# A change to a kernel

A Trainium2 kernel in raw Bass. Each change is traced through the code before it is run; then its result is given, and at the end why.

## The inputs

From the reference program:

~~~python
D_MODEL = 1024
BATCH = 1
SEQ = 1024
DEPTH = 1
DEC_BATCH = 8
DEC_SEQ = 4
PAST_LEN = 4096
PAGE_SIZE = 128
N_META = 16
MIX_WIDTH = D_MODEL
GLA_HEADS = 4
GLA_DV = MIX_WIDTH // 2 // GLA_HEADS
GLA_DK = GLA_DV // 2
GLA_GATE_RANK = 16
GLA_TAU = 16.0
GLA_CHUNK = 64
MLA_HEADS = 8
MLA_DV = MIX_WIDTH // 2 // MLA_HEADS
MLA_NOPE = 64
MLA_ROPE = 32
MLA_Q_LORA = 384
MLA_KV_LORA = 256
MLA_SCALE = (MLA_NOPE + MLA_ROPE) ** -0.5
ROPE_BASE = 10000.0
Q_BLOCK = 128
D_FF = 2816
CONV_W = 3
DN_ALPHA = (2.0 * DEPTH) ** 0.25
DN_BETA = (8.0 * DEPTH) ** -0.25
NORM_EPS = 1e-5
NEG_INF = -1e30
IN_SIZES = (GLA_HEADS * GLA_DK, GLA_HEADS * GLA_DK, GLA_HEADS * GLA_DV, GLA_HEADS * GLA_DV,
            GLA_GATE_RANK, MLA_Q_LORA, MLA_KV_LORA, MLA_ROPE)
IN_OFFSETS = tuple(int(o) for o in np.cumsum(IN_SIZES)[:-1])
IN_COLS = int(sum(IN_SIZES))
V_START = 2 * GLA_HEADS * GLA_DK
V_END = V_START + GLA_HEADS * GLA_DV
kernel_name = 'hymba_gla_mla_deepnorm_step'
~~~

The reference program's inputs, by name, type and shape:

~~~text
x_prompt: float32 [1, 1024, 1024]
x_sample: float32 [8, 4, 1024]
cache_ckv: float32 [320, 128, 256]
cache_krope: float32 [320, 128, 32]
page_table: int32 [8, 32]
state_gla: float32 [8, 4, 64, 128]
state_conv: float32 [8, 2, 2816]
meta_tokens: float32 [16, 1024]
ln_emb_g: float32 [1024]
ln_emb_b: float32 [1024]
w_in: float32 [1024, 2224]
w_gate_up: float32 [16, 256]
b_gate: float32 [256]
gla_norm_g: float32 [128]
mla_q_norm_g: float32 [384]
mla_kv_norm_g: float32 [256]
w_uq: float32 [384, 768]
w_uk: float32 [256, 512]
w_uv: float32 [256, 512]
w_o: float32 [1024, 1024]
ln1_g: float32 [1024]
ln1_b: float32 [1024]
w_ffn_in: float32 [1024, 5632]
conv_w: float32 [3, 2816]
conv_b: float32 [2816]
w_down: float32 [2816, 1024]
ln2_g: float32 [1024]
ln2_b: float32 [1024]
~~~

## The kernel

This version passes the check below. Parts that the changes do not touch are left out, as marked.

~~~python
from contextlib import ExitStack
import numpy as np
import concourse.bass as bass
from concourse import mybir
ALU = mybir.AluOpType
ACT = mybir.ActivationFunctionType
AX = mybir.AxisListType
F32 = mybir.dt.float32
F32R = mybir.dt.float32r
I32 = mybir.dt.int32
P = 128
D = 1024
KC = D // P
SEQ = 1024
N_META = 16
DEC_B, DEC_T = 8, 4
NS = DEC_B * DEC_T
T = NS + N_META + SEQ
ROWS0 = NS + N_META
NT = 1 + SEQ // P
# ... lines 21 to 23 left out
GH, GK, GV, RANK = 4, 64, 128, 16
TAU = 16.0
CH = 64
MH, NOPE, ROPE, VD = 8, 64, 32, 64
QD = NOPE + ROPE
QL, KVL = 384, 256
MLA_SCALE = QD ** -0.5
DFF = 2816
FC = DFF // P
ALPHA = 2.0 ** 0.25
EPS = 1e-5
NEG = -1e30
ZT = RANK + QL + KVL + ROPE
Z_A, Z_Q, Z_C, Z_R = 0, RANK, RANK + QL, RANK + QL + KVL
W_Q, W_K, W_V, W_G, W_TAIL = 0, 256, 512, 1024, 1536
NB = ((0, 358), (358, 358), (716, 356))
def col0(i):
    return 0 if i == 0 else ROWS0 + P * (i - 1)
def rows(i):
    return ROWS0 if i == 0 else P
C_ID, C_COS, C_SIN, C_CM, C_SN, C_SEG = 0, 128, 272, 416, 544, 608
C_N = 624
V_ROWS = {"q_norm": 0, "b_gate": 3, "gla_norm": 5, "conv_w": 6, "conv_b": 72}
V_N = 94
def shape_constants():
# ... lines 49 to 69 left out
    g = np.zeros((P, 2 * P), np.int32)
    seg = np.array([t // DEC_T if t < NS else DEC_B for t in range(ROWS0)])
    g[:ROWS0, :ROWS0] = (seg[:, None] == seg[None, :]) & (np.arange(ROWS0)[:, None] <= np.arange(ROWS0)[None, :])
# ... lines 73 to 79 stand in the diff
        limit = 229344 - base
        def at(name, shape, off, dt=F32):
            n = int(np.prod(shape[1:])) * 4
            assert off + n <= limit, (name, off, n, limit)
            return nc.alloc_sbuf_tensor_at(name, list(shape), dt, offset=base + off)
        def sem(name):
            return ctx.enter_context(nc.semaphore(name))
        ps = ctx.enter_context(nc.psum_tensor("ps", [P, 8, 512], F32))
        consts = at("consts", [P, C_N], 0)
# ... lines 89 to 97 left out
        E0 = 14688
        ident = consts[:, C_ID:C_ID + P]
# ... lines 100 to 111 left out
        zt = at("zt", [P, NT, ZT], O_ZT)
        qlat = at("qlat", [P, 2, DEC_B, MH, DEC_T], 5440)
# ... lines 114 to 122 stand in the diff
        mhalf18 = at("mhalf18", [P, NT, 2], 9056)
# ... lines 124 to 135 left out
        latent_stored = sem("latent_stored")
# ... lines 137 to 152 left out
        def dve_settle(ins):
            steps["dve"] += 1
            ins.then_inc(dve_step, 1)
            nc.vector.wait_ge(dve_step, steps["dve"])
# ... lines 157 to 169 left out
        SLABS = [("t", W_TAIL, 230), ("t", W_TAIL + 230, 230), ("t", W_TAIL + 460, 228),
# ... lines 171 to 183 left out
        MMB = 6
# ... lines 185 to 543 left out
        catT = at("catT", [P, KC, T], E0 + 68608)
# ... lines 545 to 577 left out
        mult, add, sub = ALU.mult, ALU.add, ALU.subtract
# ... lines 579 to 687 left out
            def o_copy(i):
                r = rows(i)
                act.wait_ge(o_done, i + 1)
                if i >= 2:
                    act.wait_ge(og_turned, i - 1)
                for h in range(2):
                    nc.scalar.activation(osb[i % 2][0:r, :, h, :],
                                         ps[0:r, 4 + h, 0:256].rearrange("p (m e) -> p m e", m=2),
                                         ACT.Copy).then_inc(osb_ready, 1)
# ... lines 697 to 803 left out
        qT = at("qT", [P, MH, T], E0)
        kT = at("kT", [P, MH, T], E0 + 34304)
# ... lines 806 to 808 left out
        w_uv = at("w_uv_sb", [P, 2, 512], E0 + 112128)
# ... lines 810 to 823 stand in the diff
        prep_dve = sem("prep_dve")
        uq_scaled = sem("uq_scaled")
# ... lines 826 to 838 stand in the diff
            act_at.append(act_at[-1] + ACT_N[key[0]])
            dve_at.append(dve_at[-1] + DVE_N[key[0]])
        def out_of_psum(eng, key):
            eng.wait_ge(prep_act, act_at[index[key] + 1])
            if dve_at[index[key] + 1]:
                eng.wait_ge(prep_dve, dve_at[index[key] + 1])
        def sp_d(sp):
            sp.wait_ge(u_done, 2)
            sp.wait_ge(state_ready, 2)
            sp.dma_start(w_uq[:, :, :, :], ins["w_uq"].rearrange("(k p) (h d) -> p k h d", p=P, d=QD)).then_inc(mla_loaded, 16)
# ... lines 849 to 852 left out
        def pe_prep(pe):
            pe.wait_ge(og_out, NT)
            pe.wait_ge(mla_loaded, 48)
            for g, key in enumerate(prep):
                kind, i = key[0], key[1]
                bank = g % 8
# ... lines 859 to 867 left out
                elif kind in ("cq", "ckv"):
                    r = rows(i)
                    pe.wait_ge(rms_done, i + 1)
                    for j, (c, n) in enumerate([(Z_Q + P * k, P) for k in range(3)] if kind == "cq" else
# ... lines 872 to 885 stand in the diff
                    for k in range(2):
                        last = nc.tensor.matmul(ps[:, bank, 0:n], w_uk[:, k, P * i:P * i + P], ckvT[:, k, c:c + n],
# ... lines 888 to 913 left out
        def act_prep(act):
# ... lines 915 to 917 left out
            for g, key in enumerate(prep):
# ... lines 919 to 921 left out
                act.wait_ge(prep_done, g + 1)
                bank = g % 8
                if kind == "ukT":
                    last = nc.scalar.activation(w_ukT[:, 2 * i:2 * i + 2, :, :].rearrange("p h c n -> p (h c n)"),
                                                ps[0:NOPE, bank, :], ACT.Copy)
# ... lines 927 to 936 stand in the diff
                                                ps[0:NOPE, bank, 0:n], ACT.Copy)
                elif kind == "qrT":
# ... lines 939 to 949 left out
        def dve_prep(dve):
# ... lines 951 to 958 left out
            for g, key in enumerate(prep):
# ... lines 960 to 963 left out
                bank = g % 8
# ... lines 965 to 972 left out
                    last = nc.vector.tensor_copy((kT if kind == "kn" else qT)[0:NOPE, 2 * i + 1, c:c + n],
                                                 ps[NOPE:P, bank, 0:n])
# ... lines 975 to 998 left out
            nc.vector.tensor_copy(krs[NOPE:QD, :], kT[NOPE:QD, 0, 0:NS]).then_inc(prep_dve, 1)
        score_done = sem("score_done")
        max_done = sem("max_done")
        probs_done = sem("probs_done")
        pt_done = sem("pt_done")
# ... lines 1004 to 1034 stand in the diff
                eng.wait_ge(pt_dve, group_out_at[g][1])
        def pe_d(pe):
# ... lines 1037 to 1252 stand in the diff
        slot_at = [E0 + 175296, E0, E0 + 16384]
# ... lines 1254 to 1260 stand in the diff
        spt = [at(f"spt{i}", [P, 4, P], E0 + 102912 + 2048 * i) for i in range(2)]
# ... lines 1262 to 1265 left out
        M_MAX, M_NEG, M_ALPHA, M_SUM, M_L = range(5)
# ... lines 1267 to 1280 left out
        so_scaled = sem("so_scaled")
# ... lines 1282 to 1288 stand in the diff
        N_TURN = 9
# ... lines 1290 to 1292 left out
        def slot_free(eng, z):
            if z == 0:
                eng.wait_ge(table_loaded, 16)
# ... lines 1296 to 1302 stand in the diff
            for b in samples:
# ... lines 1304 to 1315 left out
        def load_wo(h):
# ... lines 1317 to 1322 stand in the diff
                load_pages(sp, z, range(4 if z < SLOTS else 4 - POOL_PAGES), load_latents, set_loaded[z % SLOTS])
# ... lines 1324 to 1345 left out
        def wait_turn_out(eng, n):
            z, t = divmod(n, N_TURN)
            if turn_engine(t) == "act":
                eng.wait_ge(past_act, 5 * z + t // 2 + 1)
# ... lines 1350 to 1356 stand in the diff
                if z >= SLOTS:
                    pe.wait_ge(last_pages_loaded[slot], 16 * (z // SLOTS) * 4 * POOL_PAGES)
                for n, t in turns(z):
# ... lines 1360 to 1363 left out
                    for j in range(4):
                        src = ring_c[slot][:, t // 2, j, P * (t % 2):P * (t % 2) + P] if t < 8 else ring_r[z % R_SLOTS][:, j, :]
                        last = nc.tensor.transpose(ps[:, n % TURN_BANKS, P * j:P * j + P], src, ident)
                    last.then_inc(past_turned, 1)
            def scores(k):
# ... lines 1369 to 1371 left out
                bank = 4 + k % 2
# ... lines 1373 to 1386 left out
            def turn_probs(k):
                g, s, z = s_steps[k]
                pe.wait_ge(sprob_done, k + 1)
                if k >= 1:
                    pe.wait_ge(spt_out, k)
                if s is None:
                    last = nc.tensor.transpose(ps[0:NS, 6, 0:P], sprob[k % 2][:, 0:NS], ident)
                else:
                    for j in range(4):
                        last = nc.tensor.transpose(ps[:, 6, P * j:P * j + P], sprob[k % 2][:, P * j:P * j + P], ident)
                last.then_inc(spt_turned, 1)
            def values(k):
                g, s, z = s_steps[k]
                pe.wait_ge(spt_out, k + 1)
                if k >= 1:
                    pe.wait_ge(sacc_done, k)
                for j in range(1 if s is None else 4):
                    for b in range(4):
                        if s is None:
                            w, x = spt[k % 2][0:NS, 0, 32 * b:32 * b + 32], zt[0:NS, 0, Z_C:Z_C + KVL]
                        else:
                            w, x = spt[k % 2][:, j, 32 * b:32 * b + 32], ring_c[z % SLOTS][:, b, j, :]
                        last = nc.tensor.matmul(ps[32 * b:32 * b + 32, 7, 0:KVL], w, x, start=j == 0,
                                                stop=s is None or j == 3)
                last.then_inc(spv_done, 1)
# ... lines 1412 to 1438 left out
        def take_out(eng, copy, t, z, n):
            eng.wait_ge(past_turned, n + 1)
            if z >= 2:
                eng.wait_ge(ss_done, z - 2 + (z - 2) // 8 + 2)
            if t < 8:
                return copy(pastT[z % 2][:, t // 2, t % 2, :], ps[:, n % TURN_BANKS, :])
            for j in range(4):
                last = copy(pastr[z % 2][NOPE:QD, :, P * j:P * j + P],
# ... lines 1447 to 1453 stand in the diff
            def exps(k):
                g, s, z = s_steps[k]
                act.wait_ge(smax_done, k + 1)
                if k >= 2:
                    act.wait_ge(spt_turned, k - 1)
                n = NS if s is None else 512
                if s is not None:
                    nc.scalar.activation(sst_m[:, k, M_ALPHA:M_ALPHA + 1], sst_m[:, k - 1, M_MAX:M_MAX + 1], ACT.Exp,
                                         bias=sst_m[:, k, M_NEG:M_NEG + 1], scale=MLA_SCALE)
                nc.scalar.activation(sprob[k % 2][:, 0:n], ps[:, 4 + k % 2, 0:n], ACT.Exp, bias=sst_m[:, k, M_NEG:M_NEG + 1],
                                     scale=MLA_SCALE, accum_out=sst_m[:, k, M_SUM:M_SUM + 1]).then_inc(sprob_done, 1)
# ... lines 1465 to 1486 left out
            for h in (1, 0):
                act.wait_ge(wo_loaded[h], 16)
                nc.scalar.activation(wo_hi[:, 4 * h:4 * h + 4, :], wo_raw[:, 4 * h:4 * h + 4, :], ACT.Copy).then_inc(wo_high, 1)
            for g in range(2):
                act.wait_ge(so_turned, g + 1)
                nc.scalar.activation(olT[:, :, 4 * g:4 * g + 4, :, :].rearrange("p c b h t -> p c (b h t)"),
                                     ps[:, 6, 0:256].rearrange("p (c r) -> p c r", c=2), ACT.Copy).then_inc(so_out, 1)
            act.wait_ge(so_turned, 3)
# ... lines 1495 to 1501 stand in the diff
                dve.wait_ge(ss_done, k + 1)
                n = NS if s is None else 512
                x = ps[:, 4 + k % 2, 0:n]
                m = sst_m[:, k, M_MAX:M_MAX + 1]
                if s is None:
                    dve_settle(nc.vector.tensor_tensor(x, x, consts[:, C_SN + NS * g:C_SN + NS * g + NS], add))
                dve_settle(nc.vector.tensor_reduce(m, x, AX.X, ALU.max))
                if s is not None:
                    dve_settle(nc.vector.tensor_tensor(m, m, sst_m[:, k - 1, M_MAX:M_MAX + 1], ALU.max))
                nc.vector.tensor_scalar(sst_m[:, k, M_NEG:M_NEG + 1], m, -MLA_SCALE, None, mult).then_inc(smax_done, 1)
# ... lines 1512 to 1844 left out
        new_rows = at("new_rows", [18, DFF], E0 + 177088)
# ... lines 1846 to 1859 left out
        def sp_h(sp):
# ... lines 1861 to 1863 left out
            for m, (g, k) in enumerate(h_steps):
# ... lines 1865 to 1867 left out
                if k in (4, 6, 8):
# ... lines 1869 to 1875 left out
                    sp.dma_start(y[j % 6][0:r, :], h1_res[col0(i):col0(i) + r, :]).then_inc(y_loaded[j % 3], 16)
            for j in range(6, 9):
                i = h_tiles[j]
                sp.wait_ge(y_ready, j + 1)
                if i:
                    sp.dma_start(outs["y_prompt"][0, P * (i - 1):P * i, :], y[j % 6][:, :]).then_inc(y_last_stored, 16)
                else:
                    sp.dma_start(outs["y_sample"].rearrange("b t d -> (b t) d"), y[j % 6][0:NS, :]).then_inc(y_last_stored, 16)
        y_last_stored = sem("y_last_stored")
        def cols_of(g):
            return [(col0(H_GROUPS[g][0]), 0, 3 * P)] if g < 2 else [(col0(7), 0, 2 * P), (0, 2 * P, P)]
        def act_h(act):
            act.wait_ge(g_done, FC)
            act.wait_ge(new_kept, FC)
            for m, (g, k) in enumerate(h_steps):
# ... lines 1891 to 1895 left out
                nc.scalar.activation(d_hi[m % SPL][:, :], d_raw[m % RAW][:, :], ACT.Copy).then_inc(d_high, 1)
# ... lines 1897 to 1971 left out
        def pool_h(pool):
            for j, i in enumerate(h_tiles):
# ... lines 1974 to 1982 left out
                if i:
                    pool.dma_start(outs["y_prompt"][0, P * (i - 1):P * i, :], x).then_inc(y_stored[j % 3], 16)
                else:
# ... lines 1986 to 1998 stand in the diff
        def _(sp):
# ... lines 2000 to 2007 left out
        def _(act):
# ... lines 2009 to 2017 left out
        def _(dve):
# ... lines 2019 to 2027 left out
        def _(pe):
# ... lines 2029 to 2037 left out
        def _(pool):
# ... lines 2039 to 2043 left out
            pool_h(pool)
# ... lines 2045 to 2051 stand in the diff
        "w_uq", "w_uk", "w_uv", "w_o", "ln1_g", "ln1_b", "w_ffn_in", "conv_w", "conv_b", "w_down", "ln2_g", "ln2_b"]
_OUTS = {"y_prompt": (1, SEQ, D), "y_sample": (DEC_B, DEC_T, D), "ckv_prompt": (1, N_META + SEQ, KVL),
         "krope_prompt": (1, N_META + SEQ, ROPE), "gla_prompt": (1, GH, GK, GV), "conv_prompt": (1, 2, DFF),
         "ckv_sample": (DEC_B, DEC_T, KVL), "krope_sample": (DEC_B, DEC_T, ROPE),
         "gla_sample": (DEC_B, GH, GK, GV), "conv_sample": (DEC_B, 2, DFF)}
def kernel(**inputs):
    import concourse.bacc as _bacc
    from concourse import mybir as _mybir
# ... lines 2060 to 2066 stand in the diff
    outs = {n: nc.dram_tensor(f"out_{n}", s, F32, kind="ExternalOutput").ap() for n, s in _OUTS.items()}
    build(nc, ins, outs)
    r = _run(nc, [arrays], core_ids=[0])
    return tuple(r.results[0][f"out_{n}"] for n in _OUTS)
~~~

## The check

Each version is built for the chip and then run in the instruction-level simulator with its race detector on. The run must end, and the outputs must be finite and agree with the reference within bounds. A version can fail by a data race, a semaphore race, a deadlock, NaN or inf, wrong values, a read of memory that it has not written, or a refusal by the build. The simulator fills memory that was never written with NaN and refuses most reads of bytes that still belong to an earlier tile. The race detector takes semaphore waits and drains, with what follows from them, as order. Queue order serves between TensorE's matmuls and transposes, except in the row-tile case below; on another engine it does not order a compute instruction's write after an earlier compute instruction's read, whatever the distance. It also counts as data races, when nothing orders them, two engines on one PSUM bank and 32-partition quadrant, reads included; two matmuls from different row tiles of one tiling mode into one bank and quadrant; and two Pool instructions in which different Q7 cores both read or both write the same 16 partitions, the cores being counted from each operand's start partition. A wait on an engine's compute instruction covers its earlier compute instructions. Most reads of SBUF or PSUM bytes last written under another tensor's name are refused, padding included.

## Change 1, to the kernel above

~~~diff
--- before.py
+++ after.py
@@ -73,7 +73,10 @@
     g[:, P:] = (q // CH == k // CH) & (q <= k)
     s = np.ones((P, T), np.float32)
     s[:, list(range(0, NS, DEC_T)) + [NS] + list(range(ROWS0, T, CH))] = 0.0
-    return c, g, s
+    w = np.zeros((P, SEQ + 32), np.float32)
+    w[:, SEQ - P:SEQ] = c[:, C_CM:C_CM + P]
+    w[:, SEQ:] = np.tile(c[0:32, C_CM:C_CM + 32], (4, 1))
+    return c, g, s, w
 def build(nc, ins, outs):
     with ExitStack() as ctx:
         base = 16512
@@ -114,9 +117,8 @@
         qrs = at("qrs", [QD, DEC_B, MH, DEC_T], 7488)
         krs = at("krs", [QD, NS], 8512)
         mrow = at("mrow", [P, NT, 4], 8640)
-        rsum = at("rsum", [P, 2, MH, 2], 8800)
+        rsum = at("rsum", [P, 4, 2], 8800)
         mx = at("mx", [P, 2, 4], 8928)
-        rinv = at("rinv", [P, 2, MH], 8960)
         krt = at("krt", [P, 4, NT, 16], 9536)
         qrot = [at(f"qrot{i}", [P, MH, ROPE], 9536 + 1024 * i) for i in range(2)]
         rtmp = at("rtmp", [P, 4, MH, 16], 11584)
@@ -810,14 +812,15 @@
         cqT = at("cqT", [P, 3, T], E0 + 117760)
         ckvT = at("ckvT", [P, 2, T], E0 + 130624)
         v_h = at("v_h", [P, SEQ // P, 512], E0 + 139200)
-        v_m = at("v_m", [N_META, 512], E0 + 155584)
+        v_tail = at("v_tail", [N_META, 512], E0 + 155584)
         w_uk = at("w_uk_sb", [P, 2, 512], E0 + 157632)
         w_ukT = at("w_ukT", [NOPE, MH, 2, P], E0 + 161728)
         probs = [at(f"probs{i}", [P, N_META + SEQ], E0 + 117760 + 4160 * i) for i in range(2)]
-        ptb = [at(f"ptb{i}", [P, NT, P], E0 + 157632 + 4608 * i) for i in range(2)]
-        om = [at(f"om{i}", [P, 512], E0 + 102912 + 2048 * i) for i in range(2)]
-        pm = at("pm", [N_META, MH, N_META], E0 + 107008)
-        pmT = at("pmT", [N_META, MH, N_META], E0 + 107520)
+        ptb = [at(f"ptb{i}", [P, SEQ // P, P], E0 + 157632 + 4096 * i) for i in range(3)]
+        pt_tail = [at(f"pt_tail{i}", [N_META, P], E0 + 116224 + 512 * i) for i in range(2)]
+        wide = at("wide", [P, SEQ + 32], E0 + 102912)
+        rs = [at(f"rs{i}", [P, P], 9536 + 512 * i) for i in range(2)]
+        rb = [at(f"rb{i}", [P, P], 10560 + 512 * i) for i in range(2)]
         mla_loaded = sem("mla_loaded")
         prep_done = sem("prep_done")
         prep_act = sem("prep_act")
@@ -826,13 +829,13 @@
         prep = [("ukT", j) for j in range(4)]
         for i in range(NT):
             prep += [("cq", i), ("ckv", i)]
-        prep += [("vm", 0)] + [("v", i) for i in range(1, NT)]
+        prep += [("v", j) for j in range(SEQ // P)] + [("vt", 0)]
         prep += [("kn", hp, b) for hp in range(4) for b in range(3)]
         for i in range(NT + 1):
             prep += ([("qr", i)] if i < NT else []) + ([("qrT", i - 1)] if i >= 1 else [])
         prep += [("qn", hp, b) for hp in range(4) for b in range(3)] + [("qlat", 0)]
-        ACT_N = {"ukT": 1, "cq": 1, "ckv": 0, "vm": 1, "v": 1, "kn": 1, "qr": 0, "qrT": 1, "qn": 1, "qlat": 1}
-        DVE_N = {"ukT": 0, "cq": 0, "ckv": 1, "vm": 0, "v": 0, "kn": 1, "qr": 1, "qrT": 1, "qn": 1, "qlat": 0}
+        ACT_N = {"ukT": 1, "cq": 1, "ckv": 0, "vt": 1, "v": 1, "kn": 1, "qr": 0, "qrT": 1, "qn": 1, "qlat": 1}
+        DVE_N = {"ukT": 0, "cq": 0, "ckv": 1, "vt": 0, "v": 0, "kn": 1, "qr": 1, "qrT": 1, "qn": 1, "qlat": 0}
         act_at, dve_at, index = [0], [0], {}
         for g, key in enumerate(prep):
             index[key] = g
@@ -872,14 +875,12 @@
                                                [(Z_C, P), (Z_C + P, P), (Z_R, ROPE)]):
                         last = nc.tensor.transpose(ps[0:n, bank, P * j:P * j + r], zt[0:r, i, c:c + n],
                                                    ident[0:r, 0:r])
-                elif kind == "vm":
-                    out_of_psum(pe, ("ckv", NT - 1))
+                elif kind in ("v", "vt"):
+                    if g == index[("v", 0)]:
+                        out_of_psum(pe, ("ckv", NT - 1))
+                    c, n = (NS + P * i, P) if kind == "v" else (NS + SEQ, N_META)
                     for k in range(2):
-                        last = nc.tensor.matmul(ps[0:N_META, bank, :], ckvT[:, k, NS:ROWS0], w_uv[:, k, :],
-                                                start=k == 0, stop=k == 1)
-                elif kind == "v":
-                    for k in range(2):
-                        last = nc.tensor.matmul(ps[:, bank, :], ckvT[:, k, col0(i):col0(i) + P], w_uv[:, k, :],
+                        last = nc.tensor.matmul(ps[0:n, bank, :], ckvT[:, k, c:c + n], w_uv[:, k, :],
                                                 start=k == 0, stop=k == 1)
                 elif kind == "kn":
                     c, n = NB[key[2]]
@@ -927,10 +928,10 @@
                 elif kind == "cq":
                     last = nc.scalar.activation(cqT[:, :, col0(i):col0(i) + rows(i)],
                                                 ps[:, bank, 0:384].rearrange("p (k t) -> p k t", k=3)[:, :, 0:rows(i)], ACT.Copy)
-                elif kind == "vm":
-                    last = nc.scalar.activation(v_m[:, :], ps[0:N_META, bank, :], ACT.Copy)
                 elif kind == "v":
-                    last = nc.scalar.activation(v_h[:, i - 1, :], ps[:, bank, :], ACT.Copy)
+                    last = nc.scalar.activation(v_h[:, i, :], ps[:, bank, :], ACT.Copy)
+                elif kind == "vt":
+                    last = nc.scalar.activation(v_tail[:, :], ps[0:N_META, bank, :], ACT.Copy)
                 elif kind in ("kn", "qn"):
                     c, n = NB[key[2]]
                     last = nc.scalar.activation((kT if kind == "kn" else qT)[0:NOPE, 2 * i, c:c + n],
@@ -1004,31 +1005,34 @@
         pt_act = sem("pt_act")
         pt_dve = sem("pt_dve")
         pv_done = sem("pv_done")
-        om_ready = sem("om_ready")
-        meta_s = sem("meta_s")
-        att_steps = [(i, h) for i in range(1, NT) for h in range(MH)]
-        TAIL = 4
-        def keys(i):
-            return N_META + P * i
-        def pt_groups(i):
-            b = list(range(i + 1))
-            return [b[j:j + 4] for j in range(0, len(b), 4)]
-        pt_base, n_pt = [], 0
-        for i, h in att_steps:
-            pt_base.append(n_pt)
-            n_pt += len(pt_groups(i)) + (1 if h == MH - 1 else 0)
-        group_out_at = []
+        rs_ready = sem("rs_ready")
+        o_out = sem("o_out")
+        TILE_ORDER = (7, 0, 6, 1, 5, 2, 4, 3)
+        att_steps = [("tail", a) for a in range(2)]
+        att_steps += [(t, 2 * p + e) for p in range(MH // 2) for t in TILE_ORDER for e in range(2)]
+        att_jobs = [("tail", a, a) for a in range(2)]
+        att_jobs += [(t, p, 2 + 2 * (8 * p + n) + 1) for p in range(MH // 2) for n, t in enumerate(TILE_ORDER)]
+        job_of_last = {k: j for j, (_, _, k) in enumerate(att_jobs)}
+        N_ATT, N_JOBS = len(att_steps), len(att_jobs)
+        POS_T = SEQ + N_META - 32
+        X_TAIL, R_COL = 256, P
+        def n_keys(k):
+            return SEQ if att_steps[k][0] == "tail" else P * (att_steps[k][0] + 1)
+        def pt_groups(k):
+            n = n_keys(k) // P
+            g = [list(range(j, min(j + 4, n))) for j in range(0, n, 4)]
+            return g + [["tail"]] if att_steps[k][0] == "tail" else g
+        pt_base, group_out_at = [], []
         a = d = 0
-        for i, h in att_steps:
-            for j in range(len(pt_groups(i))):
+        for k in range(N_ATT):
+            pt_base.append(len(group_out_at))
+            for j in range(len(pt_groups(k))):
                 if j % 2 == 0:
                     a += 1
                 else:
                     d += 1
                 group_out_at.append((a, d))
-            if h == MH - 1:
-                a += 1
-                group_out_at.append((a, d))
+        pt_base.append(len(group_out_at))
         def wait_group_out(eng, g):
             eng.wait_ge(pt_act, group_out_at[g][0])
             if group_out_at[g][1]:
@@ -1037,216 +1041,187 @@
             pe_prep(pe)
             out_of_psum(pe, prep[-1])
             pe.wait_ge(prep_dve, dve_at[-1] + 1)
-            for h in range(MH):
-                last = nc.tensor.matmul(ps[0:N_META, 0, N_META * h:N_META * h + N_META], qT[0:QD, h, NS:ROWS0],
-                                        kT[0:QD, h, NS:ROWS0], start=True, stop=True)
-            last.then_inc(meta_s, 1)
-            pe.wait_ge(meta_s, 5)
-            for h in range(MH):
-                last = nc.tensor.transpose(ps[0:N_META, 1, N_META * h:N_META * h + N_META], pm[:, h, :],
-                                           ident[0:N_META, 0:N_META])
-            last.then_inc(meta_s, 1)
-            pe.wait_ge(meta_s, 7)
-            for h in range(MH):
-                last = nc.tensor.matmul(ps[0:N_META, 2, VD * h:VD * h + VD], pmT[:, h, :],
-                                        v_m[:, VD * h:VD * h + VD], start=True, stop=True)
-            last.then_inc(meta_s, 1)
-            pe.wait_ge(meta_s, 9)
-            for k in range(4):
-                last = nc.tensor.transpose(ps[:, 3, P * k:P * k + N_META], om[0][0:N_META, P * k:P * k + P],
-                                           ident[0:N_META, 0:N_META])
-            last.then_inc(meta_s, 1)
-            pe.wait_ge(meta_s, 11)
             def scores(k):
-                i, h = att_steps[k]
+                what, h = att_steps[k]
                 if k >= 2:
                     pe.wait_ge(probs_done, k - 1)
-                n, c = keys(i), col0(i)
-                for b in range((n + 511) // 512):
-                    w = min(512, n - 512 * b)
-                    if b == 2 and k >= 1:
-                        pe.wait_ge(probs_done, k)
-                    dst = ps[:, 2 * (k % 2) + b, 0:w] if b < 2 else ps[:, TAIL, 16 * (k % 2):16 * (k % 2) + w]
-                    last = nc.tensor.matmul(dst, qT[0:QD, h, c:c + P], kT[0:QD, h, NS + 512 * b:NS + 512 * b + w],
-                                            start=True, stop=True)
+                bank = 2 * (k % 2)
+                if what == "tail":
+                    for b in range(3):
+                        w = 512 if b < 2 else N_META
+                        for e in range(4):
+                            o = ps[32 * e:32 * e + 32, bank + b, 0:w] if b < 2 else ps[32 * e:32 * e + 32, 6 + k, X_TAIL:X_TAIL + w]
+                            hh = 4 * h + e
+                            last = nc.tensor.matmul(o, qT[0:QD, hh, NS + POS_T:NS + POS_T + 32],
+                                                    kT[0:QD, hh, NS + 512 * b:NS + 512 * b + w], start=True, stop=True)
+                else:
+                    c, n = NS + P * what, n_keys(k)
+                    for b in range((n + 511) // 512):
+                        w = min(512, n - 512 * b)
+                        last = nc.tensor.matmul(ps[:, bank + b, 0:w], qT[0:QD, h, c:c + P],
+                                                kT[0:QD, h, NS + 512 * b:NS + 512 * b + w], start=True, stop=True)
                 last.then_inc(score_done, 1)
             def turn_probs(k):
-                i, h = att_steps[k]
                 pe.wait_ge(probs_done, k + 1)
-                for j, blocks in enumerate(pt_groups(i)):
+                for j, blocks in enumerate(pt_groups(k)):
                     g = pt_base[k] + j
                     if g >= 2:
                         wait_group_out(pe, g - 2)
                     for t, b in enumerate(blocks):
-                        if b == 0:
-                            last = nc.tensor.transpose(ps[0:N_META, 5 + g % 2, P * t:P * t + P],
-                                                       probs[k % 2][:, 0:N_META], ident)
+                        if b == "tail":
+                            last = nc.tensor.transpose(ps[0:N_META, 4 + g % 2, 0:P], probs[k % 2][:, SEQ:SEQ + N_META], ident)
                         else:
-                            c = N_META + P * (b - 1)
-                            last = nc.tensor.transpose(ps[:, 5 + g % 2, P * t:P * t + P], probs[k % 2][:, c:c + P], ident)
+                            last = nc.tensor.transpose(ps[:, 4 + g % 2, P * t:P * t + P], probs[k % 2][:, P * b:P * b + P], ident)
                     last.then_inc(pt_done, 1)
-            def values(k):
-                i, h = att_steps[k]
-                wait_group_out(pe, pt_base[k] + len(pt_groups(i)) - 1)
-                if h == 0 and i > 1:
-                    pe.wait_ge(om_ready, i - 1)
-                o = ps[:, 7, VD * h:VD * h + VD]
-                nc.tensor.matmul(o, ptb[k % 2][0:N_META, 0, :], v_m[:, VD * h:VD * h + VD], start=True, stop=False)
-                for b in range(1, i + 1):
-                    last = nc.tensor.matmul(o, ptb[k % 2][:, b, :], v_h[:, b - 1, VD * h:VD * h + VD],
-                                            start=False, stop=b == i)
+            def values(j):
+                what, p, k = att_jobs[j]
+                bank = 6 + j % 2
+                pe.wait_ge(rs_ready, j + 1)
+                if j >= 2:
+                    pe.wait_ge(o_out, j - 1)
+                nc.tensor.transpose(ps[:, bank, R_COL:R_COL + P], rs[j % 2][:, :], ident)
+                wait_group_out(pe, pt_base[k + 1] - 1)
+                if what == "tail":
+                    for e2, b in [(e2, b) for e2 in range(2) for b in range(SEQ // P + 1)]:
+                        for e in (2 * e2, 2 * e2 + 1):
+                            h = 4 * p + e
+                            o = ps[VD * (e % 2):VD * (e % 2) + VD, bank, 32 * (e // 2):32 * (e // 2) + 32]
+                            w, x = (v_h[:, b, VD * h:VD * h + VD], ptb[k % 3][:, b, 32 * e:32 * e + 32]) if b < SEQ // P else \
+                                (v_tail[:, VD * h:VD * h + VD], pt_tail[k][:, 32 * e:32 * e + 32])
+                            last = nc.tensor.matmul(o, w, x, start=b == 0, stop=b == SEQ // P)
+                else:
+                    for b in range(what + 1):
+                        for e in range(2):
+                            h = 2 * p + e
+                            last = nc.tensor.matmul(ps[VD * e:VD * e + VD, bank, 0:P], v_h[:, b, VD * h:VD * h + VD],
+                                                    ptb[(k - 1 + e) % 3][:, b, :], start=b == 0, stop=b == what)
                 last.then_inc(pv_done, 1)
-            def turn_outputs(i):
-                pe.wait_ge(om_ready, i)
-                g = pt_base[MH * i - 1] + len(pt_groups(i))
-                wait_group_out(pe, g - 2)
-                for k in range(4):
-                    last = nc.tensor.transpose(ps[:, 5 + g % 2, P * k:P * k + P], om[i % 2][:, P * k:P * k + P], ident)
-                last.then_inc(pt_done, 1)
-            n = len(att_steps)
-            for k in range(n + 2):
-                if k < n:
-                    scores(k)
-                if 1 <= k <= n:
-                    if k - 1 >= MH and att_steps[k - 1][1] == 0:
-                        values(k - 2)
-                        turn_outputs(att_steps[k - 2][0])
-                        turn_probs(k - 1)
-                        continue
-                    turn_probs(k - 1)
-                if k >= 2:
-                    values(k - 2)
-            turn_outputs(NT - 1)
+            scores(0)
+            scores(1)
+            for k in range(N_ATT + 1):
+                if k + 2 < N_ATT:
+                    scores(k + 2)
+                if k < N_ATT:
+                    turn_probs(k)
+                if k - 1 in job_of_last:
+                    values(job_of_last[k - 1])
         def act_d(act):
             act_prep(act)
-            act.wait_ge(meta_s, 4)
-            nc.scalar.activation(pm[:, :, :], pm[:, :, :], ACT.Exp, scale=MLA_SCALE).then_inc(meta_s, 1)
-            act.wait_ge(meta_s, 6)
-            nc.scalar.activation(pmT[:, :, :].rearrange("p h q -> p (h q)"), ps[0:N_META, 1, 0:P], ACT.Copy).then_inc(meta_s, 1)
-            act.wait_ge(meta_s, 10)
-            nc.scalar.activation(catT[:, GH:KC, NS:ROWS0], ps[:, 3, :].rearrange("p (k t) -> p k t", k=4)[:, :, 0:N_META],
-                                 ACT.Copy).then_inc(meta_s, 1)
             def exps(k):
-                i, h = att_steps[k]
+                what, h = att_steps[k]
                 act.wait_ge(max_done, k + 1)
                 if k >= 2:
-                    g = pt_base[k - 2] + len(pt_groups(att_steps[k - 2][0]))
-                    act.wait_ge(pt_done, g)
-                if h == 0 and i >= 3:
-                    act.wait_ge(om_ready, i - 2)
-                n = min(keys(i), 1024)
-                nm = mx[:, k % 2, 2:3]
-                last = nc.scalar.activation(probs[k % 2][:, 0:n], ps[:, 2 * (k % 2):2 * (k % 2) + 2, :].rearrange("p b c -> p (b c)")[:, 0:n],
-                                            ACT.Exp, bias=nm, scale=MLA_SCALE, accum_out=rsum[:, i % 2, h, 0:1])
-                if keys(i) > 1024:
-                    last = nc.scalar.activation(probs[k % 2][:, 1024:1040], ps[:, TAIL, 16 * (k % 2):16 * (k % 2) + 16],
-                                                ACT.Exp, bias=nm, scale=MLA_SCALE, accum_out=rsum[:, i % 2, h, 1:2])
+                    act.wait_ge(pt_done, pt_base[k - 1])
+                n = n_keys(k)
+                s = ps[:, 2 * (k % 2):2 * (k % 2) + 2, :].rearrange("p b c -> p (b c)")
+                last = nc.scalar.activation(probs[k % 2][:, 0:n], s[:, 0:n], ACT.Exp, bias=mx[:, k % 2, 2:3], scale=-1.0,
+                                            accum_out=rsum[:, k % 4, 0:1])
+                if what == "tail":
+                    last = nc.scalar.activation(probs[k % 2][:, SEQ:SEQ + N_META], ps[:, 6 + k, X_TAIL:X_TAIL + N_META],
+                                                ACT.Exp, bias=mx[:, k % 2, 2:3], scale=-1.0, accum_out=rsum[:, k % 4, 1:2])
                 last.then_inc(probs_done, 1)
             def pt_out(k):
-                i, h = att_steps[k]
-                for j, blocks in enumerate(pt_groups(i)):
+                for j, blocks in enumerate(pt_groups(k)):
                     if j % 2:
                         continue
                     g = pt_base[k] + j
                     act.wait_ge(pt_done, g + 1)
-                    if k >= 2 and j == 0:
-                        act.wait_ge(pv_done, k - 1)
-                    src = ps[:, 5 + g % 2, :].rearrange("p (b q) -> p b q", b=4)
+                    if j == 0 and k >= 3:
+                        act.wait_ge(pv_done, sum(1 for _, _, q in att_jobs if q < k - 3) + 1)
                     b0, m = blocks[0], len(blocks)
-                    if b0 == 0:
-                        last = nc.scalar.activation(ptb[k % 2][0:N_META, 0, :], src[0:N_META, 0, :], ACT.Copy)
-                        if m > 1:
-                            last = nc.scalar.activation(ptb[k % 2][:, 1:m, :], src[:, 1:m, :], ACT.Copy)
+                    if b0 == "tail":
+                        last = nc.scalar.activation(pt_tail[k][:, :], ps[0:N_META, 4 + g % 2, 0:P], ACT.Copy)
                     else:
-                        last = nc.scalar.activation(ptb[k % 2][:, b0:b0 + m, :], src[:, 0:m, :], ACT.Copy)
+                        last = nc.scalar.activation(ptb[k % 3][:, b0:b0 + m, :],
+                                                    ps[:, 4 + g % 2, 0:P * m].rearrange("p (b q) -> p b q", b=m), ACT.Copy)
                     last.then_inc(pt_act, 1)
-            def om_copy(i):
-                g = pt_base[MH * i - 1] + len(pt_groups(i))
-                act.wait_ge(pt_done, g + 1)
-                nc.scalar.activation(catT[:, GH:KC, col0(i):col0(i) + P],
-                                     ps[:, 5 + g % 2, :].rearrange("p (k t) -> p k t", k=4), ACT.Copy).then_inc(pt_act, 1)
-            n = len(att_steps)
-            for k in range(n + 1):
-                if k >= 1:
-                    if k - 1 >= MH and att_steps[k - 1][1] == 0:
-                        om_copy(att_steps[k - 2][0])
+            def r_copy(j):
+                act.wait_ge(pv_done, j + 1)
+                if j >= 2:
+                    act.wait_ge(o_out, j - 1)
+                nc.scalar.activation(rb[j % 2][:, :], ps[:, 6 + j % 2, R_COL:R_COL + P], ACT.Copy).then_inc(r_out, 1)
+            for k in range(N_ATT + 2):
+                if k < N_ATT:
+                    exps(k)
+                if 1 <= k <= N_ATT:
                     pt_out(k - 1)
-                if k < n:
-                    exps(k)
-            om_copy(NT - 1)
+                if k - 2 in job_of_last:
+                    r_copy(job_of_last[k - 2])
         def dve_d(dve):
             dve_prep(dve)
-            dve.wait_ge(meta_s, 1)
-            s = ps[0:N_META, 0, 0:P].rearrange("p (h k) -> p h k", h=MH)
-            cm = consts[0:N_META, C_CM:C_CM + N_META].unsqueeze(1).broadcast_to((N_META, MH, N_META))
-            r0 = rinv[0:N_META, 0, :]
-            nc.vector.tensor_tensor(pm[:, :, :], s, cm, add).then_inc(meta_s, 1)
-            dve.wait_ge(meta_s, 2)
-            nc.vector.tensor_reduce(r0, pm[:, :, :], AX.X, ALU.max).then_inc(meta_s, 1)
-            dve.wait_ge(meta_s, 3)
-            nc.vector.tensor_tensor(pm[:, :, :], pm[:, :, :], r0.unsqueeze(2).broadcast_to((N_META, MH, N_META)),
-                                    sub).then_inc(meta_s, 1)
-            dve.wait_ge(meta_s, 5)
-            dve_settle(nc.vector.tensor_reduce(r0, pm[:, :, :], AX.X, add))
-            dve_settle(nc.vector.reciprocal(r0, r0))
-            dve.wait_ge(meta_s, 8)
-            nc.vector.tensor_tensor(om[0][0:N_META, :].rearrange("p (h v) -> p h v", h=MH),
-                                    ps[0:N_META, 2, :].rearrange("p (h v) -> p h v", h=MH),
-                                    r0.unsqueeze(2).broadcast_to((N_META, MH, VD)), mult).then_inc(meta_s, 1)
             def maxes(k):
-                i, h = att_steps[k]
+                what, h = att_steps[k]
                 dve.wait_ge(score_done, k + 1)
                 if k >= 2:
                     dve.wait_ge(probs_done, k - 1)
-                n = keys(i)
+                n = n_keys(k)
                 s = ps[:, 2 * (k % 2):2 * (k % 2) + 2, :].rearrange("p b c -> p (b c)")
-                t = ps[:, TAIL, 16 * (k % 2):16 * (k % 2) + 16]
-                m = min(n, 1024)
-                x = s[:, n - P:m]
-                last = nc.vector.tensor_tensor(x, x, consts[:, C_CM:C_CM + m - (n - P)], add)
-                if n > 1024:
-                    last = nc.vector.tensor_tensor(t, t, consts[:, C_CM + m - (n - P):C_CM + P], add)
-                dve_settle(last)
-                last = nc.vector.tensor_reduce(mx[:, k % 2, 0:1], s[:, 0:m], AX.X, ALU.max)
-                if n > 1024:
-                    last = nc.vector.tensor_reduce(mx[:, k % 2, 1:2], t, AX.X, ALU.max)
-                    dve_settle(last)
-                    last = nc.vector.tensor_tensor(mx[:, k % 2, 0:1], mx[:, k % 2, 0:1], mx[:, k % 2, 1:2], ALU.max)
-                dve_settle(last)
-                nc.vector.tensor_scalar(mx[:, k % 2, 2:3], mx[:, k % 2, 0:1], -MLA_SCALE, None, mult).then_inc(max_done, 1)
+                m = mx[:, k % 2, :]
+                if what == "tail":
+                    x, t = s[:, POS_T:SEQ], ps[:, 6 + k, X_TAIL:X_TAIL + N_META]
+                    c = wide[:, SEQ:SEQ + 32]
+                    last = dve_settle(nc.vector.tensor_tensor(x, x, c[:, 0:SEQ - POS_T], add))
+                    nc.vector.tensor_tensor_reduce(out=s[:, 0:n], in0=s[:, 0:n], in1=wide[:, 0:1].broadcast_to((P, n)),
+                                                   scale=-MLA_SCALE, scalar=-NEG, op0=add, op1=ALU.min, accum_out=m[:, 0:1])
+                    dve_settle(nc.vector.tensor_tensor_reduce(out=t, in0=t, in1=c[:, SEQ - POS_T:32], scale=-MLA_SCALE, scalar=-NEG,
+                                                              op0=add, op1=ALU.min, accum_out=m[:, 1:2]))
+                    last = nc.vector.tensor_tensor(m[:, 2:3], m[:, 0:1], m[:, 1:2], ALU.min)
+                else:
+                    last = nc.vector.tensor_tensor_reduce(out=s[:, 0:n], in0=s[:, 0:n], in1=wide[:, SEQ - n:SEQ], scale=-MLA_SCALE,
+                                                          scalar=-NEG, op0=add, op1=ALU.min, accum_out=m[:, 2:3])
+                last.then_inc(max_done, 1)
             def pt_out(k):
-                i, h = att_steps[k]
-                for j, blocks in enumerate(pt_groups(i)):
+                for j, blocks in enumerate(pt_groups(k)):
                     if j % 2 == 0:
                         continue
                     g = pt_base[k] + j
                     dve.wait_ge(pt_done, g + 1)
-                    if k >= 2:
-                        dve.wait_ge(pv_done, k - 1)
+                    if k >= 3:
+                        dve.wait_ge(pv_done, sum(1 for _, _, q in att_jobs if q < k - 3) + 1)
                     b0, m = blocks[0], len(blocks)
-                    nc.vector.tensor_copy(ptb[k % 2][:, b0:b0 + m, :],
-                                          ps[:, 5 + g % 2, 0:P * m].rearrange("p (b q) -> p b q", b=m)).then_inc(pt_dve, 1)
-            def normalise(i):
-                dve.wait_ge(pv_done, MH * i)
-                r = rinv[:, i % 2, :]
-                if i == NT - 1:
-                    dve_settle(nc.vector.tensor_tensor(rsum[:, i % 2, :, 0], rsum[:, i % 2, :, 0], rsum[:, i % 2, :, 1], add))
-                dve_settle(nc.vector.reciprocal(r, rsum[:, i % 2, :, 0]))
-                if i >= 3:
-                    g = pt_base[MH * (i - 2) - 1] + len(pt_groups(i - 2))
-                    dve.wait_ge(pt_done, g + 1)
-                nc.vector.tensor_tensor(om[i % 2][:, :].rearrange("p (h v) -> p h v", h=MH),
-                                        ps[:, 7, :].rearrange("p (h v) -> p h v", h=MH),
-                                        r.unsqueeze(2).broadcast_to((P, MH, VD)), mult).then_inc(om_ready, 1)
-            n = len(att_steps)
-            for k in range(n + 1):
-                if k < n:
-                    maxes(k)
-                if k >= 1:
-                    if k - 1 >= MH and att_steps[k - 1][1] == 0:
-                        normalise(att_steps[k - 2][0])
+                    nc.vector.tensor_copy(ptb[k % 3][:, b0:b0 + m, :],
+                                          ps[:, 4 + g % 2, 0:P * m].rearrange("p (b q) -> p b q", b=m)).then_inc(pt_dve, 1)
+            def row_sums(j):
+                what, p, k = att_jobs[j]
+                dve.wait_ge(probs_done, k + 1)
+                if j >= 2:
+                    dve.wait_ge(pv_done, j - 1)
+                if what == "tail":
+                    dve_settle(nc.vector.tensor_tensor(rsum[:, k, 0:1], rsum[:, k, 0:1], rsum[:, k, 1:2], add))
+                    last = nc.vector.reciprocal(rs[j % 2][:, :], rsum[:, k, 0:1].broadcast_to((P, P)))
+                else:
+                    a = (k - 1) % 4
+                    last = nc.vector.reciprocal(rs[j % 2][:, :].rearrange("p (e v) -> p e v", e=2),
+                                                rsum[:, a:a + 2, 0:1].broadcast_to((P, 2, VD)))
+                last.then_inc(rs_ready, 1)
+            def o_copy(j):
+                what, p, k = att_jobs[j]
+                dve.wait_ge(pv_done, j + 1)
+                dve.wait_ge(r_out, j + 1)
+                bank = 6 + j % 2
+                if what == "tail":
+                    for e in range(2):
+                        a = slice(VD * e, VD * e + VD)
+                        last = nc.vector.tensor_tensor(
+                            catT[a, GH + 2 * p:GH + 2 * p + 2, NS + SEQ:T],
+                            ps[a, bank, 0:64].rearrange("p (a q) -> p a q", a=2)[:, :, 16:32],
+                            rb[j % 2][a, :].rearrange("p (a b q) -> p a b q", a=2, b=2)[:, :, e, 16:32], mult)
+                else:
+                    c = NS + P * what
+                    last = nc.vector.tensor_tensor(catT[:, GH + p, c:c + P], ps[:, bank, 0:P], rb[j % 2][:, :], mult)
+                last.then_inc(o_out, 1)
+            dve.wait_ge(mla_loaded, 64)
+            maxes(0)
+            for k in range(N_ATT + 2):
+                if k + 1 < N_ATT:
+                    maxes(k + 1)
+                if 1 <= k <= N_ATT:
                     pt_out(k - 1)
-            normalise(NT - 1)
+                if k - 1 in job_of_last:
+                    row_sums(job_of_last[k - 1])
+                if k - 2 in job_of_last:
+                    o_copy(job_of_last[k - 2])
+        r_out = sem("r_out")
         SLOTS = 3
         SETS = DEC_B // 4 * N_PAGES // 4
         n_pool = ins["cache_ckv"].shape[0]
@@ -1254,7 +1229,7 @@
         ring_c = [at(f"ring_c{i}", [P, 4, 4, KVL], slot_at[i]) for i in range(SLOTS)]
         R_SLOTS = 9
         ring_r = [at(f"ring_r{i}", [P, 4, P], E0 + o)
-                  for i, o in enumerate((126080, 128128, 130752, 132800, 135104, 137152, 167872, 191680, 193728))]
+                  for i, o in enumerate((126080, 128128, 130752, 132800, 135104, 137152, 169920, 191680, 193728))]
         pastT = [at(f"pastT{i}", [P, 4, 2, 512], o) for i, o in enumerate((E0 + 32768, E0 + 139200))]
         pastr = [at(f"pastr{i}", [QD, 4, 512], o) for i, o in enumerate((E0 + 117760, E0 + 155584))]
         sprob = [at(f"sprob{i}", [P, 512], E0 + 163776 + 2048 * i) for i in range(2)]
@@ -1282,7 +1257,6 @@
         so_turned = sem("so_turned")
         so_out = sem("so_out")
         s_steps = [(g, None if s < 0 else s, 8 * g + s) for g in range(2) for s in range(-1, 8)]
-        PT_ALL = group_out_at[-1]
         wo_hi = at("wo_hi", [P, KC, D], E0, F32R)
         wo_lo = at("wo_lo", [P, KC, D], E0 + 35840, F32R)
         wo_raw = at("wo_raw", [P, KC, D], E0 + 35840)
@@ -1296,7 +1270,7 @@
                 eng.wait_ge(prep_done, index[("ckv", NT - 1)] + 1)
                 eng.wait_ge(latent_stored, 96)
             if z == 1:
-                eng.wait_ge(pt_act, PT_ALL[0])
+                eng.wait_ge(score_done, N_ATT)
             if z >= SLOTS:
                 eng.wait_ge(spv_done, z - SLOTS + 1 + (z - SLOTS) // 8 + 1)
         def load_pages(eng, z, pages, load, loaded, samples=range(4)):
@@ -1317,6 +1291,8 @@
             nc.sync.dma_start(wo_raw[:, 4 * h:4 * h + 4, :], ins["w_o"][512 * h:512 * h + 512, :]
                               .rearrange("(k p) n -> p k n", p=P)).then_inc(wo_loaded[h], 16)
         def sp_e(sp):
+            sp.wait_ge(prep_done, index[("qn", 3, 2)] + 1)
+            sp.dma_start(wide[:, :], ins["c_wide"]).then_inc(mla_loaded, 16)
             sp.dma_start(ptab[:, :], ins["page_table"].rearrange("(a b) n -> a (b n)", a=1)).then_inc(table_loaded, 16)
             for z in range(SETS):
                 slot_free(sp, z)
@@ -1350,7 +1326,8 @@
             else:
                 eng.wait_ge(past_dve, 4 * z + t // 2 + 1)
         def pe_e(pe):
-            pe.wait_ge(pt_act, PT_ALL[0])
+            wait_group_out(pe, pt_base[-1] - 1)
+            pe.wait_ge(o_out, N_JOBS)
             def turn_set(z):
                 slot = z % SLOTS
                 pe.wait_ge(set_loaded[slot], 16 * (16 + (z // SLOTS) * 4 * (4 - POOL_PAGES)))
@@ -1447,7 +1424,7 @@
                             ps[ROPE * j:ROPE * j + ROPE, n % TURN_BANKS, :].rearrange("p (b k) -> p b k", b=4))
             return last
         def act_e(act):
-            act.wait_ge(pt_dve, PT_ALL[1])
+            act.wait_ge(o_out, N_JOBS)
             act.wait_ge(latent_stored, 96)
             def copy(dst, src):
                 return nc.scalar.activation(dst, src, ACT.Copy)
@@ -1495,7 +1472,7 @@
             nc.scalar.activation(catT[:, GH:KC, 0:NS], ps[:, 0, 0:P].rearrange("p (k t) -> p k t", k=4),
                                  ACT.Copy).then_inc(so_out, 1)
         def dve_e(dve):
-            dve.wait_ge(pt_act, PT_ALL[0])
+            dve.wait_ge(o_out, N_JOBS)
             dve.wait_ge(latent_stored, 96)
             def maxes(k):
                 g, s, z = s_steps[k]
@@ -1986,13 +1963,11 @@
                     pool.dma_start(outs["y_sample"].rearrange("b t d -> (b t) d"), x[0:NS, :]).then_inc(y_stored[j % 3], 16)
                 if j == 2:
                     pool.wait_ge(new_out, 6)
-                    pool.dma_start(outs["conv_sample"].rearrange("b j f -> (b j) f"), new_rows[0:16, :]).then_inc(conv_stored, 16)
-                    pool.dma_start(outs["conv_prompt"][0], new_rows[16:18, :]).then_inc(conv_stored, 16)
+                    pool.dma_start(outs["conv_sample"].rearrange("b j f -> (b j) f"), new_rows[0:16, :]).then_inc(latent_stored, 16)
+                    pool.dma_start(outs["conv_prompt"][0], new_rows[16:18, :]).then_inc(latent_stored, 16)
             for j in range(3):
                 pool.wait_ge(y_stored[j], 32)
             pool.wait_ge(y_last_stored, 48)
-            pool.wait_ge(conv_stored, 32)
-        conv_stored = sem("conv_stored")
         end = sem("end")
         block = ctx.enter_context(nc.Block())
         @block.sync
@@ -2045,7 +2020,7 @@
             for i in range(XS):
                 pool.wait_ge(h_stored[i], 16 * (3 if i == 0 else 2))
             pool.wait_ge(state_stored, 48)
-            pool.wait_ge(latent_stored, 96)
+            pool.wait_ge(latent_stored, 96 + 32)
             nc.gpsimd.drain().then_inc(end, 1)
 _INS = ["x_prompt", "x_sample", "cache_ckv", "cache_krope", "page_table", "state_gla", "state_conv", "meta_tokens",
         "ln_emb_g", "ln_emb_b", "w_in", "w_gate_up", "b_gate", "gla_norm_g", "mla_q_norm_g", "mla_kv_norm_g",
@@ -2060,7 +2035,7 @@
     from concourse.bass_utils import run_bass_kernel_spmd as _run
     nc = _bacc.Bacc("TRN2", target_bir_lowering=False, num_devices=1)
     arrays = {f"in_{n}": np.ascontiguousarray(inputs[n]) for n in _INS}
-    for n, a in zip(("c_f32", "c_mask", "c_scan"), shape_constants()):
+    for n, a in zip(("c_f32", "c_mask", "c_scan", "c_wide"), shape_constants()):
         arrays[f"in_{n}"] = a
     ins = {n[3:]: nc.dram_tensor(n, a.shape, _mybir.dt.from_np(a.dtype), kind="ExternalInput").ap()
            for n, a in arrays.items()}
~~~

### Trace

**Step 1. Inventory, in diff order.**
- `shape_constants` returns a fourth array `w`, [128, 1056].
- `rsum` becomes [P,4,2] and `rinv` goes.
- `v_m` becomes `v_tail`. `ptb` has three 4096-byte buffers. `pt_tail`, `wide`, `rs`, `rb` are new; `om`, `pm`, `pmT` go.
- Prep gets `v` tiles at `NS + P*i` plus `vt`.
- Attention is rebuilt: 66 steps, 34 jobs; score banks 0-3, transposes 4-5, outputs 6-7; semaphores `rs_ready`, `o_out`, `r_out`. The meta block goes.
- `ring_r[6]` moves to E0+169920. `slot_free` for z=1 waits on `score_done`. SP loads `wide` on `mla_loaded`. The phase-E waits use `o_out`.
- `conv_stored` merges into `latent_stored`, whose last wait is 128.

**Step 2. Space.** `wide` covers E0+102912..107136. `w_uv` starts at 112128, so 9216 bytes precede it, the size of `w_uq` [P,3,8,96]. SP waits `prep_done >= index[("qn",3,2)]+1`, and only `qlat` follows. By the visible names the projections that use `w_uq` are finished then. `ptb` ends at 157632+12288 = 169920, exactly the end of `w_ukT`. `pt_tail` covers 116224..117248, between `w_uv` (ends 116224) and `cqT` (117760). `rs` and `rb` cover 9536..11584, over `qrot`. `probs` ends at 126080, where `ring_r[0]` starts. `ring_r[6]` at 169920..171968 clears `ptb[2]` and stays below ring slot 0 at 175296. Declarations left out (1262-1265) could name something there; this cannot be decided from the print.

**Step 3. Do `rs` and `rb` overwrite live `qrot`?** DVE writes `rs` after `probs_done`, which follows `max_done`, `score_done` and hence all of PE's prep. DVE's own earlier writes are covered by the waited-on `max_done`. ACT's `rb` waits on `pv_done`. Ordered.

**Step 4. Prep.** `v` tile 0 reads `ckvT` columns 32..159, spanning two source tiles. `out_of_psum(pe, ("ckv", NT - 1))` runs first, at `g == index[("v", 0)]`, and covers every tile. `vt` reads columns 1056..1071. `v_tail` is written from 16 rows. Counts in `ACT_N` and `DVE_N` match one final instruction each.

**Step 5. Softmax algebra.** The reduce stores -scale·(s+mask) and its minimum, seeded 1e30, is -scale·max. `exps` uses `scale=-1.0` with that bias, giving exp(scale·(s-max)). A masked entry is about 1e29, so its exp is 0. For tile t, n = 128(t+1) and `wide[:, SEQ-n:SEQ]` ends in the causal block. Tail queries are positions 1008..1039; `c[:,0:16]` masks keys 1008..1023 and `c[:,16:32]` keys 1024..1039. In the tail, `wide[:, 0:1]` is zero. Each instruction has one PSUM tensor input and one SBUF input. The Trainium skill on PSUM allows VectorE at most one PSUM tensor input, which holds here.

**Step 6. Same-engine hazards on DVE.** Could `m[:,2:3]` read stale minima, which the skill's VectorE page warns of? The second reduce is inside `dve_settle`, and a wait on it covers the first. The mask add is settled before the large reduce. `last = dve_settle(...)` gives None but is reassigned before `.then_inc`. The tail `rsum` add is settled before `reciprocal`.

**Step 7. PSUM accumulation bits.** In `values(2)`, bank 6, the transpose to columns 128..255 comes first, then head 0 into partitions 0-63 and head 1 into 64-127, interleaved over b. Does one `start` wipe the other's partial sum? The skill's PSUM page puts the clear at bank × written quadrants, and these differ. In the tail, e=0,1 complete all nine blocks before e=2,3 start in the same quadrants, because `e2` is the outer loop. Cleared bits keep the transposed data. Tail scores put four heads in four quadrants; the extra scores sit at columns 256..271 of bank 6+k, read before `values(k)`, since `turn_probs(k)` waits on `probs_done`.

**Step 8. Bank sharing.** ACT `r_copy(j)` waits `pv_done >= j+1`. DVE `o_copy(j)` also waits `r_out >= j+1`, so the two reads of bank 6+j%2 do not meet. PE `values(j)` waits `o_out >= j-1`. Banks 4 and 5 are guarded by `wait_group_out(pe, g - 2)`. `scores(k)` waits `probs_done >= k-1`, behind `maxes(k-2)` too.

**Step 9. Buffer rotation.** `ptb[k%3]` was last used by step k-3. k=3: count 0+1, job 0. k=5: 2+1 = 3, job 2, steps 2 and 3. k=7: 3+1 = 4, job 3, steps 4 and 5. k=65: step 62 is in job 32 (last 63); jobs with q<62 number 32, so 33. All right. `rsum[:,k%4]`: step k-4's job has its `row_sums` at DVE iteration k-2 at the latest; `maxes(k)` comes at k-1 and its `max_done` gates `exps(k)`. Closed. `mx[k%2]` waits `probs_done >= k-1`; `rs` waits `pv_done >= j-1`; `rb` waits `o_out >= j-1`; `probs` waits `pt_base[k-1]`.

**Step 10. Deadlock.** First trips: PE scores 0 and 1, then `scores(2)` waits `exps(0)`, which needs only `maxes(0)`. Turning step 0, group 2 waits for ACT's copy of group 0, behind `exps(1)`, which needs `maxes(1)` from scores already issued. `values(0)` at PE k=1 needs `row_sums(0)` at DVE k=1; before it lies `maxes(2)`, with `scores(2)` issued at PE k=0. Middle trip, job with last 5: PE k=6 needs DVE k=6, whose `maxes(7)` uses scores issued at PE k=5. `o_copy` at DVE k needs `values` from PE k-1 and `r_copy` from ACT k. Last: PE ends at k=66 with job 33; ACT and DVE finish it at k=67. No cycle.

**Step 11. Output layout.** Row e·64+v of the transposed `rs` holds head e's reciprocals; pairs land in chunk GH+p. Tail column 64a+32b+q matches head 4p+2a+b at chunk GH+2p+a, partition 64b, and `16:32` keeps positions 1024..1039. Columns 32..1071 are all written.

**Step 12. Phase E and semaphores.** `score_done >= 66` frees `qT`, where slots 1 and 2 lie (up to 32768 of 34304). PE, ACT and DVE wait `o_out >= 34`, implying all PV, `rb` copies and transposes. ACT also has `o_out` for DVE-written `catT`. `mla_loaded` reaches 64 only after PE passed 48, since SP waits on `prep_done`. Can the new `latent_stored` increments meet a wait for 96? They follow `new_out` in phase H, behind phase E's waits for 96; the final wait takes all 128. Semaphores: three removed, three added.

**Step 13. Weighing.** No fault follows from the printed lines. Residual risks are a hidden tenant at E0+169920 or E0+116224, and the builder's acceptance of `tensor_tensor_reduce`. The riskiest new access is the three-way `ptb` rewrite, closed by `wait_ge(pv_done, sum(...) + 1)`. The forecast is a pass.

Verdict before the run: it passes the check (chance of passing: 77 in 100).

### Result

The version passed the check. It also gave the right result on a Trainium2 chip.

## Why change 1 passed

A near version failed with a data race:

~~~text
PsumBankConflict: PSUM bank conflict (core 0): Activation READ(ps) and the earlier PE WRITE(ps) both use PSUM bank 6, partitions 0-31, and nothing orders them: the earlier instruction is PE instruction #2453 and engine Activation is only synchronized with PE instructions through #2442.
Prior Instruction I-10355 :  PE Matmult out=[dt.float32@ps_set+3072:[[4096, 64], [1, 32]]] in=[dt.float32@ptb0_129_set+640:[[1024, 128], [1, 32]], dt.float32@v_h_123_set+2560:[[4096, 128], [1, 64]]] start_tensor_calc=False stop_tensor_calc=False tile_size=(128, 64) tile_position=(0, 0) 
[cut]
~~~

From that version to this one (the hunks that bear on the fault; 3 others are left out):

~~~diff
--- before.py
+++ after.py
@@ -1007,5 +1007,4 @@
         pv_done = sem("pv_done")
         rs_ready = sem("rs_ready")
-        r_done = sem("r_done")
         o_out = sem("o_out")
         TILE_ORDER = (7, 0, 6, 1, 5, 2, 4, 3)
@@ -1081,5 +1080,5 @@
                 if j >= 2:
                     pe.wait_ge(o_out, j - 1)
-                nc.tensor.transpose(ps[:, bank, R_COL:R_COL + P], rs[j % 2][:, :], ident).then_inc(r_done, 1)
+                nc.tensor.transpose(ps[:, bank, R_COL:R_COL + P], rs[j % 2][:, :], ident)
                 wait_group_out(pe, pt_base[k + 1] - 1)
                 if what == "tail":
@@ -1138,5 +1137,5 @@
                     last.then_inc(pt_act, 1)
             def r_copy(j):
-                act.wait_ge(r_done, j + 1)
+                act.wait_ge(pv_done, j + 1)
                 if j >= 2:
                     act.wait_ge(o_out, j - 1)
@@ -1187,5 +1186,5 @@
                 dve.wait_ge(probs_done, k + 1)
                 if j >= 2:
-                    dve.wait_ge(r_done, j - 1)
+                    dve.wait_ge(pv_done, j - 1)
                 if what == "tail":
                     dve_settle(nc.vector.tensor_tensor(rsum[:, k, 0:1], rsum[:, k, 0:1], rsum[:, k, 1:2], add))
~~~

The tightest place is the shared output bank `6 + j % 2`. PE writes the transposed reciprocals into columns 128 to 255 and then the value sums into columns 0 to 127 (0 to 63 in a tail job) of that same bank, while ACT has to read the first part.

The near version put `r_done` on the transpose, and of its own job `r_copy` waited only for that. ACT could therefore read bank 6 while the matmuls of the same job were still writing it. The message shows this: the PE write has `ptb0` offset 640 and `v_h` offset 2560, which is tail job 0, head 0, block 5, at column 0 of bank 6. ACT was synchronized with PE only through #2442, and the write is #2453. Disjoint columns do not help: the check and the PSUM page both decide by bank and quadrant.

Here `act.wait_ge(pv_done, j + 1)` follows the job's last matmul. DVE then waits `r_out >= j + 1` before its own read, and PE reuses the bank only after `o_out >= j - 1`. With `r_done` gone, `row_sums` waits `pv_done >= j - 1`, which also covers the transpose that read `rs[j % 2]`.

The trace in hindsight. Step 8 decided it: it named `pv_done >= j+1`, then `r_out`, then `o_out`; the first of these is the protection the near version lacked. It did not say that the transpose and the matmuls share the bank inside one job, but step 7 had set that out.

One statement is false. Step 5 says "Each instruction has one PSUM tensor input and one SBUF input"; the tail's minimum over `m[:, 0:1]` and `m[:, 1:2]` has two SBUF inputs and none in PSUM. The at-most-one PSUM rule still holds. The recounted totals stand: 66 steps, 34 jobs, and 33 for k=65.

Step 2 rested partly on left-out lines. The pass settles that doubt and the builder's acceptance of `tensor_tensor_reduce` for this build.

To carry over. When one PSUM bank holds a transpose result and a later accumulation of the same job, and TensorE does not wait for the read before the accumulation, check that what releases another engine's read covers the last TensorE write to that bank and quadrant, not only the write that produced the columns being read.
